# A change to a kernel

A Trainium2 kernel in Tile. Each change is traced through the code before it is run; then its result is given, and at the end why.

## The inputs

From the reference program:

~~~python
D_MODEL = 1024
BATCH = 1
SEQ = 256
DEPTH = 2
N_MEM = 256
HEAD_DIM = 64
ROPE_THETA = 500000.0
ROPE_FRACTION = 4
RMS_EPS = 1e-6
NEG_INF = -1e30
TINY = 1e-20
DSA_HEADS = 8
DSA_IDX_HEADS = 8
DSA_IDX_DIM = 32
DSA_TOPK = 256
DSA_QBLOCK = 128
MOBA_HEADS = 8
MOBA_BLOCK = 256
MOBA_TOPK = 3
MOBA_QBLOCK = 32
NSA_HEADS = 16
NSA_GROUPS = 4
NSA_CMP_LEN = 32
NSA_CMP_STRIDE = 16
NSA_SEL_LEN = 64
NSA_SEL_TOPK = 16
NSA_WINDOW = 512
NSA_QBLOCK = 32
NSA_FORCE = 1e4
MEM_HEADS = 4
MEM_HEAD_DIM = 128
D_FF = ((8 * D_MODEL + 3 * 256 - 1) // (3 * 256)) * 256
AB_SIZES = (DSA_HEADS * HEAD_DIM, HEAD_DIM, HEAD_DIM, DSA_IDX_HEADS * DSA_IDX_DIM, DSA_IDX_DIM, DSA_IDX_HEADS, MOBA_HEADS * HEAD_DIM, MOBA_HEADS * HEAD_DIM, MOBA_HEADS * HEAD_DIM)
AB_WIDTH = sum(AB_SIZES)
AB_MIX_WIDTH = (DSA_HEADS + MOBA_HEADS) * HEAD_DIM
C_SIZES = (NSA_HEADS * HEAD_DIM,) + (NSA_GROUPS * HEAD_DIM,) * 6 + (NSA_HEADS * 3,)
C_WIDTH = sum(C_SIZES)
C_MIX_WIDTH = NSA_HEADS * HEAD_DIM
def setup_inputs(seed=0):
    out = dict(first_inputs(seed))
    for name, value in second_inputs(seed + 1).items():
        if name != "x":
            out[name + "_2"] = value
    return out
def setup_inputs(seed=0):
    import zlib
    import numpy as np
    out = dict(_drawn_inputs(seed))
    spreads = {}
    factors = {'norm_mem': 8.0,
     'norm_mem_src': 8.0,
     'dsa_q_norm': 8.0,
     'dsa_k_norm': 8.0,
     'moba_q_norm': 8.0,
     'moba_k_norm': 6.549,
     'nsa_q_norm': 8.0,
     'nsa_kcmp_norm': 8.0,
     'nsa_ksel_norm': 8.0,
     'nsa_kwin_norm': 8.0,
     'nsa_cmp_pos_k': 8.0,
     'mem_q_norm': 8.0,
     'mem_k_norm': 8.0,
     'norm1_g_2': 3.481,
     'pool_scale_2': 8.0,
     'conv_b_2': 14.545,
     'rg_b_r_2': 44.74,
     'rg_b_i_2': 64.0,
     'norm2_g_2': 12.571,
     'router_group_b_2': 28.091,
     'router_expert_b_2': 44.747,
     'norm_f_g_2': 8.164}
    for name, (base, spread) in spreads.items():
        noise = np.random.default_rng([zlib.crc32(name.encode()), seed]).standard_normal(out[name].shape)
        drawn = base * np.exp(spread * noise) if base else spread * noise
        out[name] = jnp.asarray(drawn.astype(out[name].dtype))
    for name, factor in factors.items():
        out[name] = (out[name] * factor).astype(out[name].dtype)
    return out
~~~

## The kernel

This version passes the check below. Parts that the changes do not touch are left out, as marked.

~~~python
import numpy as np
from contextlib import ExitStack
import concourse.bass as bass
import concourse.tile as tile
from concourse import mybir
FT = mybir.dt.float32
FR = mybir.dt.float32r
BF = mybir.dt.bfloat16
I32 = mybir.dt.int32
AF = mybir.ActivationFunctionType
OP = mybir.AluOpType
AX = mybir.AxisListType
# ... lines 13 to 40 left out
class Kern:
# ... lines 42 to 85 left out
    def _split(self, j, half):
        key, want = self.plan[j]
        if not want:
            if half:
                self.spl[j] = self.rawt.pop(j)
# ... lines 91 to 100 left out
        else:
            self.spl[j][0].t.append(hi)
            self.spl[j][1].t.append(lo)
            self.rawt.pop(j)
    def wget(self, name, idx, r0, nk, c0, n, split=True):
        key = (name, tuple(idx), r0, nk, c0, n)
        if self.dry:
            self.order.append((key, split))
# ... lines 109 to 114 left out
        return self.spl.pop(i)
# ... lines 116 to 150 left out
    def tick(self, us=0.0):
        self.clk += us
        while self.defer and self.defer[0][0] <= self.clk:
            self.defer.pop(0)[1]()
# ... lines 155 to 160 left out
    def flush(self):
        while self.defer:
            due, fn = self.defer.pop(0)
# ... lines 164 to 167 left out
    def fill(self, us):
        end = self.clk + us
        while self.clk < end and self.fillers:
# ... lines 171 to 173 left out
            except StopIteration:
                self.fillers.pop(0)
# ... lines 176 to 178 left out
    def run(self, gen):
        for c in gen:
            self.tick(c)
# ... lines 182 to 195 left out
    def norm_tok(self, xf, outs=None):
# ... lines 197 to 200 left out
        for t in range(2):
# ... lines 202 to 214 left out
            xs.append(o)
# ... lines 216 to 252 left out
    def first_proj(self, xs, hname, specs, epi):
        w = []
        for name, idx, c0, n in specs:
            nk = 8 if n <= 256 else 4
            w.append([(k, self.wget(name, idx, k * 128, nk, c0, n)) for k in range(0, KT, nk)])
# ... lines 258 to 275 left out
    def outp(self, y, xh, xl, name, idx, r0, nk, start, stop, ts=(0, 1), hold=None):
        if hold:
            wh, wl = hold[0]
        else:
            wh, wl = self.wget(name, idx, r0, nk, 0, D)
            if hold is not None:
                hold.append((wh, wl))
# ... lines 283 to 535 left out
    def out_filler(self, name, y, OTh, OTl):
# ... lines 537 to 540 left out
        def add(c):
            self.fillers.append(gen(c, (0, 1) if c < 2 else (0,)))
# ... lines 543 to 545 left out
    def mixer_ab(self):
# ... lines 547 to 595 left out
        F = self.fillers
        F.append(self.proj_x(xT, "ab_w_in", (0,), 0, 512, qk_epi("qa", None, lambda d: self.stack_q(d, 8, lambda h: qaT[:, h:h + 4]))))
        F.append(self.proj_x(xT, "ab_w_in", (0,), 936, 512, qk_epi("qb", None, lambda d: self.stack_q(d, 8, lambda h: qbT[:, h:h + 4]))))
        F.append(self.proj_x(xT, "ab_w_in", (0,), 1448, 512, qk_epi("kb", self.kg["kb"], lambda d: self.stack_k(d, 8, lambda j: kbT[:, j]))))
        F.append(self.proj_x(xT, "ab_w_in", (0,), 1960, 512, v_epi(vb, "vb")))
        self.fill(6.0)
        idx_T()
        self.mem_T(0)
# ... lines 604 to 627 left out
                nc.vector.match_replace(out=work[t], in_to_replace=m8, in_values=work[t], imm_value=SENT)
            self.fill(1.3)
        nc.vector.tensor_scalar(work[1], work[1], SENT, None, op0=OP.is_equal)
        nc.vector.scalar_tensor_tensor(work[0], work[0], SENT, self.diag01, op0=OP.is_equal, op1=OP.mult)
        for t in range(2):
            nc.vector.tensor_scalar(selb[t], work[t], -1.0, -NEG, op0=OP.add, op1=OP.mult)
        K = self
        y = []
        self.need("vb")
        OTh = self.xt.tile([128, 8, S], FR, tag="xth", name="OTh")
        OTl = self.xt.tile([128, 8, S], FR, tag="xtl", name="OTl")
        class Unit:
            def __init__(u, h):
                u.h = h
                u.p, u.e = h // 2, h % 2
            def s(u):
                dsa = u.h < 8
                if dsa:
                    K.need("qa")
                    q, k = qaT[:, u.h, :], kaT[:, :, 0, :]
                else:
                    K.need("qb")
                    K.need("kb")
                    q, k = qbT[:, u.h - 8, :], kbT[:, :, u.h - 8, :]
                b = K.bank("S")
                if dsa:
                    K.mm(b[:, 0:128], K.identb, selb[0], True, False)
                    K.mm(b[:, 128:384], K.identb, selb[1], False, False)
                else:
                    K.mm(b[:, 0:128], K.identb, K.diagb, True, False)
                    K.mm(b[:, 256:384], K.identb, K.diagb, False, False)
                for j in range(2):
                    K.mm(b[:, 0:128], q[:, 0:128], k[:, j, 0:128], False, j == 1)
                for j in range(2):
                    K.mm(b[:, 128:384], q[:, 128:256], k[:, j, :], False, j == 1)
                K.tick(0.6)
                u.nm = K.sm.tile([128, 2], FT, tag="nm", name="nm", bufs=4)
                u.sm = K.sm.tile([128, 2], FT, tag="se", name="se", bufs=4)
                u.P = at.tile([128, 384], FT, tag="P", name="P", bufs=3)
                for t, sl in ((0, slice(0, 128)), (1, slice(128, 384))):
                    nc.vector.tensor_reduce(u.nm[:, t:t + 1], b[:, sl], axis=AX.X, op=OP.max, negate=True)
                for t, sl in ((0, slice(0, 128)), (1, slice(128, 384))):
                    nc.scalar.activation(u.P[:, sl], b[:, sl], AF.Exp, bias=u.nm[:, t:t + 1], accum_out=u.sm[:, t:t + 1])
            def a2(u):
                nc.vector.reciprocal(u.sm, u.sm)
                for t, sl in ((0, slice(0, 128)), (1, slice(128, 384))):
                    nc.vector.tensor_scalar(u.P[:, sl], u.P[:, sl], u.sm[:, t:t + 1], None, op0=OP.mult)
            def b(u):
                b = K.bank("PT")
                for i in range(3):
                    nc.tensor.transpose(b[:, i * 128:(i + 1) * 128], u.P[:, i * 128:(i + 1) * 128], K.ident)
                K.tick(0.33)
                u.PT = at.tile([128, 384], FT, tag="PT", name="PT", bufs=4)
                if u.e:
                    nc.vector.tensor_copy(u.PT, b[:, :384])
                else:
                    nc.scalar.activation(u.PT, b[:, :384], AF.Copy)
            def c(u):
                if not u.e:
                    u0[0] = u
                    return
                O = K.bank("O")
                for k in range(2):
                    for w in (u0[0], u):
                        es = slice(64 * w.e, 64 * w.e + 64)
                        if w.h < 8:
                            v = kvi[:, k, 64:128]
                        else:
                            K.need("vb")
                            v = vb[:, k, (w.h - 8) * 64:(w.h - 7) * 64]
                        if k == 0:
                            K.mm(O[es, 0:256], v, w.PT[:, 0:256], True, False)
                        else:
                            K.mm(O[es, 128:256], v, w.PT[:, 256:384], False, True)
                K.tick(0.75)
                nc.scalar.activation(OTh[:, u.p, :], O[:, :256], AF.Copy)
                nc.vector.tensor_tensor(OTl[:, u.p, :], O[:, :256], OTh[:, u.p, :], op=OP.subtract)
                if u.p % 2:
                    if not y:
                        K.need("vb")
# ... lines 708 to 718 stand in the diff
        kcD = at.tile([128, 4, 2, 16], FT, name="kcD")
        vcS = at.tile([16, 4, 64], FT, name="vcS")
        w2 = at.tile([64, 2, 64], FT, name="w2")
        posT = at.tile([128, 2, 32], FT, tag="PC", name="posT", bufs=2)
        cmpb = at.tile([128, 2, 2, 15], BF, name="cmpb")
        valid = at.tile([128, 2], FT, name="valid")
        ip = at.tile([128, 2, 2, 15], I32, name="ip")
        nc.gpsimd.iota(ip, pattern=[[-128, 2], [0, 2], [16, 15]], base=31, channel_multiplier=-1)
        nc.vector.tensor_scalar(cmpb, ip, 0.0, NEG, op0=OP.is_gt, op1=OP.mult)
        nc.vector.tensor_scalar(valid, ip[:, :, 0, 0], 0.0, None, op0=OP.is_le)
        nc.vector.memset(kcD, 0.0)
        for r in range(2):
            rs = slice(64 * r, 64 * r + 64)
            nc.scalar.dma_start(posT[rs], self.a["cmp_pos"])
        nc.scalar.dma_start(w2, self.a["cmp_w2"])
        qrT = at.tile([128, 16, S], FR, name="qrT")
        kswT = at.tile([128, 2, 4, 2, S], FR, name="kswT")
        vs = at.tile([128, 2, 256], FT, name="vs")
        vw = at.tile([128, 2, 256], FT, name="vw")
        kwt = at.tile([128, 2, 256], FT, tag="P", name="kwt", bufs=3)
        gts = at.tile([128, 2, 48], FT, name="gts")
        cT = [self.wk.tile([128, XW], FR, tag="xs", name="cT", bufs=3) for _ in range(2)]
        def kv_epi(t, b):
            self.stack_q([b], 8, lambda h: cT[h // 4][:, :4 * S].rearrange("p (g n) -> p g n", g=4), (t,), 2.5)
        def cmp_gen(j):
            wh, wl = self.wget("cmp_w1", (j,), 0, 32, 0, 64)
            hb = self.bank("hid")
            for l in range(32):
                rhs = cT[j][:, l:l + 79 * 16 + 1:16]
                self.mm(hb[:64, :80], wh[:, l, :], rhs, l == 0, False)
                self.mm(hb[:64, :80], wl[:, l, :], rhs, False, l == 31)
                if l % 8 == 7:
                    yield 1.0
            hc = at.tile([64, 1], FT, tag="hc", name="hc", bufs=2)
            nc.vector.tensor_copy(hc, hb[:64, 64:65])
            hs = at.tile([64, 64], FT, tag="hs", name="hs", bufs=2)
            nc.scalar.activation(hs, hb[:64, :64], AF.Silu, bias=hc)
            def second():
                ob = self.bank("c2")
                for g in range(4):
                    self.mm(ob[:15, g * 64:(g + 1) * 64], hs[:, g * 16:g * 16 + 15], w2[:, j, :], True, True)
                ov = ob[:15, :256].rearrange("p (g d) -> p g d", g=4)
                if j:
                    nc.scalar.activation(vcS[:15], ov, AF.Copy)
                    done.add("vc")
                    return
                kn = at.tile([16, 4, 2, 64], FT, tag="PC", name="kn", bufs=2)
                nc.scalar.activation(kn[:15, :, 0, :], ov, AF.Copy)
                sq = at.tile([16, 4, 64], FT, tag="PC", name="ksq", bufs=2)
                ss = at.tile([16, 4], FT, name="kss")
                v = kn[:15, :, 0, :]
                nc.vector.tensor_tensor(sq[:15], v, v, op=OP.mult)
                nc.vector.tensor_reduce(ss[:15], sq[:15], axis=AX.X, op=OP.add)
                nc.gpsimd.tensor_scalar(ss[:15], ss[:15], 1.0 / 64, EPS, op0=OP.mult, op1=OP.add)
                nc.gpsimd.tensor_tensor(ss[:15], ss[:15], self.mhalf[:15, :4], op=OP.pow)
                nc.vector.tensor_tensor(v, v, ss[:15, :, None].to_broadcast([15, 4, 64]), op=OP.mult)
                nc.vector.tensor_tensor(v, v, self.kg["kc"][:15, None, :].to_broadcast([15, 4, 64]), op=OP.mult)
                nc.vector.tensor_copy(kn[:15, :, 1, :], v)
                def T():
                    b = self.bank("kcT")
                    for g in range(4):
                        nc.tensor.transpose(b[:, g * 16:g * 16 + 15], kn[:15, g].rearrange("p r d -> p (r d)"), self.ident[:15, :15])
                    bv = b[:, :64].rearrange("p (g n) -> p g n", g=4)
                    for r in range(2):
                        rs = slice(64 * r, 64 * r + 64)
                        nc.vector.tensor_copy(kcD[rs, :, r, :15], bv[rs, :, :15])
                    done.add("kc")
                self.later(4.0, T)
            self.later(1.5, second)
        def k_norm_T(srcs, br, name):
            d = [self.wk.tile([128, 256], FT, tag="kn", name="knt", bufs=4) for t in range(2)]
            self.head_norm(srcs, 4, 64, self.kg[name], d)
            self.rope(d, 4, 64, name)
            def T():
                self.stack_k(d, 4, lambda j: kswT[:, j, :, br, :])
                done.add(name)
            self.later(6.0, T)
        def ks_epi(banks):
            k_norm_T([b[:, :256] for b in banks], 0, "ks")
        def v1_epi(banks):
# ... lines 799 to 833 left out
        self.run(self.proj_x(xT, "nsa_w_in", (0,), 0, 512, q_epi(0)))
        self.run(cmp_gen(0))
        self.run(cmp_gen(1))
        self.run(self.proj_x(xT, "nsa_w_in", (0,), 1536, 256, ks_epi, nk=8))
        self.run(self.proj_x(xT, "nsa_w_in", (0,), 1792, 448, v1_epi))
        self.run(self.proj_x(xT, "nsa_w_in", (0,), 2240, 368, v2_epi))
        F.append(self.proj_x(xT, "nsa_w_in", (0,), 512, 512, q_epi(1)))
# ... lines 841 to 872 left out
                    for e in range(2):
                        c = e * 256 + t * 128
                        nc.tensor.transpose(b[:15, c:c + 128], u.P[:, 2 * t + e, :], K.ident)
                K.tick(0.44)
                PCs[u.p] = at.tile([16, 2, S], FT, tag="PC", name="PC", bufs=2)
                nc.scalar.activation(PCs[u.p][:15], b[:15].rearrange("p (e n) -> p e n", e=2), AF.Copy)
            def c(u):
                pass
        class Unit:
            def __init__(u, h, t):
                u.h, u.t = h, t
                u.p, u.e, u.g = h // 2, h % 2, h // 4
            def s(u):
                K.need("ks")
                K.need("kw")
                t = u.t
                N = 256 if t else 128
                u.N = N
                b = K.bank("S")
                bv = b[:, :2 * N].rearrange("p (r n) -> p r n", r=2)
                K.mm(bv[:, :, N - 128:], K.identb, K.diagb[:, None, :].to_broadcast([128, 2, 128]), True, False)
                for j in range(2):
                    K.mm(bv, qrT[:, u.h, t * 128:(t + 1) * 128], kswT[:, j, u.g, :, 0:N], False, j == 1)
                K.tick(0.55 if t else 0.33)
                u.nm = K.sm.tile([128, 2], FT, tag="nm", name="nm", bufs=4)
                u.sm = K.sm.tile([128, 2], FT, tag="se", name="se", bufs=4)
                u.P = at.tile([128, 2, 256], FT, tag="P", name="P", bufs=3)
                nc.vector.tensor_reduce(u.nm, bv, axis=AX.X, op=OP.max, negate=True)
                for r in range(2):
                    nc.scalar.activation(u.P[:, r, :N], bv[:, r, :], AF.Exp, bias=u.nm[:, r:r + 1], accum_out=u.sm[:, r:r + 1])
            def a2(u):
                nc.vector.reciprocal(u.sm, u.sm)
                nc.vector.tensor_tensor(u.sm, u.sm, gts[:, u.t, 3 * u.h + 1:3 * u.h + 3], op=OP.mult)
                for r, eng in enumerate((nc.vector, nc.gpsimd)):
                    eng.tensor_scalar(u.P[:, r, :u.N], u.P[:, r, :u.N], u.sm[:, r:r + 1], None, op0=OP.mult)
            def b(u):
                if u.t == 0:
                    PTs[u.h] = K.wk.tile([128, XW], FT, tag="xs", name="PT", bufs=3)[:, :768].rearrange("p (r n) -> p r n", r=2)
                pt = PTs[u.h]
                b = K.bank("PT")
                nk = u.N // 128
                for r in range(2):
                    for k in range(nk):
                        c = r * u.N + k * 128
                        nc.tensor.transpose(b[:, c:c + 128], u.P[:, r, k * 128:(k + 1) * 128], K.ident)
                K.tick(0.22 * nk)
                bv = b[:, :2 * u.N].rearrange("p (r n) -> p r n", r=2)
                if u.t == 0:
                    nc.scalar.activation(pt[:, :, 0:128], bv, AF.Copy)
                else:
                    nc.scalar.activation(pt[:, 0, 128:384], bv[:, 0, :], AF.Copy)
                    nc.vector.tensor_copy(pt[:, 1, 128:384], bv[:, 1, :])
            def c(u):
                if not (u.e and u.t):
                    return
                K.need("v")
                K.need("vc")
                pt, pc = (PTs.pop(u.h - 1), PTs.pop(u.h)), PCs.pop(u.p)
                O = K.bank("O")
                gs = slice(u.g * 64, u.g * 64 + 64)
                es = [slice(0, 64), slice(64, 128)]
                for e in range(2):
                    K.mm(O[es[e], 0:256], vcS[:15, u.g, :], pc[:15, e, :], True, False)
                for k in range(2):
                    for r, v in enumerate((vs, vw)):
                        for e in range(2):
                            if k == 0:
                                K.mm(O[es[e], 0:256], v[:, 0, gs], pt[e][:, r, 0:256], False, False)
                            else:
                                K.mm(O[es[e], 128:256], v[:, 1, gs], pt[e][:, r, 256:384], False, r == 1)
                K.tick(2.0)
                nc.scalar.activation(OTh[:, u.p, :], O[:, :256], AF.Copy)
                nc.vector.tensor_tensor(OTl[:, u.p, :], O[:, :256], OTh[:, u.p, :], op=OP.subtract)
                if u.p % 2:
                    if not y:
                        y.append(K.new_y())
                    out_fill(u.p // 2)
        units = []
        for p in range(8):
            units.append(Cmp(p))
# ... lines 953 to 961 stand in the diff
                self.fill(0.5)
            elif self.defer:
                self.flush()
            else:
                raise RuntimeError(name)
    def rep(self, ap, n, w):
        return ap[:, None, :].to_broadcast([128, n, w])
    def mem_T(self, i):
        V = self.nc.vector
        ms = []
        for t in range(2):
            m = self.wk.tile([128, XW], FT, tag="xs", name="memx", bufs=3)
            self.nc.sync.dma_start(m[:, :D], self.a["mem"][0][t * 128:(t + 1) * 128, :])
            V.memset(m[:, D:D + 1], 0.032)
            ms.append(m)
        self.memT = self.split_T(self.norm_tok(ms, ms), f"m{i}")
    def mem_gain(self, i):
        gk = self.tp.tile([128, 128], FT, name=f"mgk{i}")
        self.nc.vector.scalar_tensor_tensor(gk, self.hp[:, 512 + 128 * i:640 + 128 * i], 128.0 ** -0.5,
                                            self.hp[:, 768 + 128 * i:896 + 128 * i], op0=OP.mult, op1=OP.mult)
        return gk
    def mem_kv(self, i):
        nc, mp, V = self.nc, self.mp, self.nc.vector
        kmT = mp.tile([128, 4, S], FT, tag="kmT", name="kmT", bufs=1)
        vm = mp.tile([128, 2, 512], FT, tag="vm", name="vm", bufs=1)
        self.kv = (kmT, vm)
        gk = self.mgk[i]
        hi, lo = self.memT
        def piece(c):
            wh, wl = self.wget("mem_w_kv", (i,), 0, 8, 256 * c, 256)
            b = self.bank("kv")
            for t in range(2):
                ts_ = slice(t * 128, (t + 1) * 128)
                for k in range(8):
                    self.mm3(b[:, t * 256:(t + 1) * 256], hi[:, k, ts_], lo[:, k, ts_], wh[:, k, :], wl[:, k, :], k == 0, k == 7)
                    if k % 4 == 3:
                        yield 1.3
            bs = [b[:, t * 256:(t + 1) * 256] for t in range(2)]
            if c >= 2:
                nc.scalar.activation(vm[:, :, 256 * (c - 2):256 * (c - 1)], b.rearrange("p (t n) -> p t n", t=2), AF.Copy)
                self.done.add(f"mkv{i}{c}")
                return
            d = [self.wk.tile([128, 256], FT, tag="kn", name="mkt", bufs=4) for t in range(2)]
            self.head_norm(bs, 2, 128, gk, d)
            def T():
                b = self.bank("kmT")
                for h in range(2):
                    for t in range(2):
                        o = h * 256 + t * 128
                        nc.tensor.transpose(b[:, o:o + 128], d[t][:, h * 128:(h + 1) * 128], self.ident)
                self.evac(kmT[:, 2 * c:2 * c + 2, :], b.rearrange("p (h n) -> p h n", h=2))
                self.done.add(f"mkv{i}{c}")
            self.later(4.0, T)
        return [piece(c) for c in range(4)]
    def mem_attn(self, i):
        nc, at, K = self.nc, self.at, self
        xs = self.norm_tok(self.xr)
        qT = at.tile([128, 4, S], FT, tag="qmT", name="qmT", bufs=1)
        def q_epi(t, b):
            d = at.tile([128, 512], FT, tag="mq", name="mq", bufs=2)
            self.head_norm([b], 4, 128, None, [d])
            def T():
                b = self.bank("tT")
                for k in range(4):
                    nc.tensor.transpose(b[:, k * 128:(k + 1) * 128], d[:, k * 128:(k + 1) * 128], self.ident)
                self.evac(qT[:, :, t * 128:(t + 1) * 128], b.rearrange("p (k n) -> p k n", k=4))
# ... lines 1028 to 1033 stand in the diff
        y = []
        OTh = at.tile([128, 4, S], FR, tag="mOh", name="mOh", bufs=1)
        OTl = at.tile([128, 4, S], FR, tag="mOl", name="mOl", bufs=1)
        hold = [[], []]
        class Unit:
            def __init__(u, h, t):
                u.h, u.t = h, t
            def s(u):
                K.need(f"mq{i}{u.t}")
                b = K.bank("S")
                K.mm(b[:, :256], qT[:, u.h, u.t * 128:(u.t + 1) * 128], kmT[:, u.h, :], True, True)
                K.tick(0.45)
                u.nm = K.sm.tile([128, 2], FT, tag="nm", name="nm", bufs=4)
                u.sm = K.sm.tile([128, 2], FT, tag="se", name="se", bufs=4)
                u.P = at.tile([128, 256], FT, tag="mP", name="mP", bufs=4)
                nc.vector.tensor_reduce(u.nm[:, :1], b[:, :256], axis=AX.X, op=OP.max, negate=True)
                nc.scalar.activation(u.P, b[:, :256], AF.Exp, bias=u.nm[:, :1], accum_out=u.sm[:, :1])
            def a2(u):
                nc.vector.reciprocal(u.sm[:, :1], u.sm[:, :1])
                nc.vector.tensor_scalar(u.P, u.P, u.sm[:, :1], None, op0=OP.mult)
            def b(u):
                b = K.bank("PT")
                for k in range(2):
                    nc.tensor.transpose(b[:, k * 128:(k + 1) * 128], u.P[:, k * 128:(k + 1) * 128], K.ident)
                K.tick(0.22)
                u.PT = at.tile([128, 256], FT, tag="mPT", name="mPT", bufs=4)
                K.evac(u.PT, b[:, :256])
            def c(u):
                ts_ = slice(u.t * 128, (u.t + 1) * 128)
                O = K.bank("O")
                for k in range(2):
                    K.mm(O[:, :128], vm[:, k, u.h * 128:(u.h + 1) * 128], u.PT[:, k * 128:(k + 1) * 128], k == 0, k == 1)
                K.tick(0.45)
                nc.scalar.activation(OTh[:, u.h, ts_], O[:, :128], AF.Copy)
                nc.vector.tensor_tensor(OTl[:, u.h, ts_], O[:, :128], OTh[:, u.h, ts_], op=OP.subtract)
                if u.h % 2:
                    if not y:
                        y.append(K.new_y())
                    c = u.h // 2
                    K.fillers.append(K.outp(y[0], lambda k: OTh[:, 2 * c + k, :], lambda k: OTl[:, 2 * c + k, :],
                                            "mem_w_o", (i,), 256 * c, 2, c == 0, c == 1, (u.t,), hold[c]))
# ... lines 1075 to 1086 stand in the diff
        def first(t, b):
            sg = at.tile([128, S], FT, tag="fs", name="fs", bufs=2)
            nc.scalar.activation(sg, b[:, :256], AF.Silu)
            nc.vector.tensor_tensor(sg, sg, b[:, 256:], op=OP.mult)
            def T():
                b = self.bank("fT")
                for m in range(2):
                    nc.tensor.transpose(b[:, m * 128:(m + 1) * 128], sg[:, m * 128:(m + 1) * 128], self.ident)
                ts_ = slice(t * 128, (t + 1) * 128)
                bv = b[:, :256].rearrange("p (m n) -> p m n", m=2)
                nc.scalar.activation(hh0[:, :, ts_], bv, AF.Copy)
                nc.vector.tensor_tensor(hl0[:, :, ts_], bv, hh0[:, :, ts_], op=OP.subtract)
            self.later(2.5, T)
        xh, xl = self.first_proj(xs, "hf", [("ffn_w_in", (i,), 0, 256), ("ffn_w_in", (i,), DFF, 256)], first)
        y = self.new_y()
        NG = DFF // 256
        prev = (0, hh0, hl0)
        for j in range(1, NG):
            if True:
                bs = [self.bank("gu"), self.bank("gu")]
                for q in range(2):
                    wh, wl = self.wget("ffn_w_in", (i,), 0, 8, q * DFF + j * 256, 256)
                    for m in range(2):
                        o = bs[m][:, q * 256:(q + 1) * 256]
                        ms = slice(m * 128, (m + 1) * 128)
                        for k in range(8):
                            self.mm3(o, wh[:, k, ms], wl[:, k, ms], xh[:, k, :], xl[:, k, :], k == 0, k == 7)
                        self.tick(2.6)
                hh = at.tile([128, 2, S], FR, tag="fh", name="fh", bufs=2)
                hl = at.tile([128, 2, S], FR, tag="fl", name="fl", bufs=2)
                for m in range(2):
                    sg = at.tile([128, S], FT, tag="fs", name="fs", bufs=2)
                    nc.scalar.activation(sg, bs[m][:, :256], AF.Silu)
                    nc.vector.tensor_tensor(sg, sg, bs[m][:, 256:], op=OP.mult)
                    nc.scalar.activation(hh[:, m, :], sg, AF.Copy)
                    nc.vector.tensor_tensor(hl[:, m, :], sg, hh[:, m, :], op=OP.subtract)
                cur = (j, hh, hl)
            if j == NG - 1:
                two = (prev, cur)
                hold = [[], []]
                for t in range(2):
                    for c, (pj, ph, pl) in enumerate(two):
                        self.run(self.outp(y, lambda k: ph[:, k, :], lambda k: pl[:, k, :], "ffn_w_out", (i,), 256 * pj, 2,
                                           False, c == 1, (t,), hold[c]))
            elif prev is not None:
                pj, ph, pl = prev
                self.run(self.outp(y, lambda k: ph[:, k, :], lambda k: pl[:, k, :], "ffn_w_out", (i,), 256 * pj, 2,
# ... lines 1134 to 1139 stand in the diff
        xh, xl = self.split_T(xs, "hz")
        r_ = at.tile([128, 8, S], FT, tag="r", name="r_")
        T_ = at.tile([128, 8, S], FT, tag="T", name="T_")
        pv = at.tile([128, 9, 8], FT, name="pv")
        nc.sync.dma_start(pv, self.a["chan_params"])
        pw = at.tile([128, 4, 128], FT, name="pw")
        nc.sync.dma_start(pw, self.a["pool_w_t"])
        rw = at.tile([128, 2, 8, 64], FT, name="rw")
        nc.sync.dma_start(rw, self.a["rg_w_t"])
        sp = at.tile([128, 4, 8], FT, name="sp")
        s0, s1, s2, s3 = (sp[:, i, :] for i in range(4))
        lam = pv[:, 7, :]
        V = nc.vector
        V.tensor_scalar(s0, lam, -1.0, None, op0=OP.mult)
        V.tensor_tensor(s1, s0, lam, op=OP.min)
        nc.scalar.activation(s1, s1, AF.Exp)
        V.tensor_scalar(s2, s1, 2.0, None, op0=OP.add)
        V.reciprocal(s2, s2)
        V.tensor_tensor(s1, s1, s2, op=OP.mult)
        V.tensor_tensor(s2, s1, s1, op=OP.mult)
        V.memset(s3, 1.0 / 17)
        for c in (15, 13, 11, 9, 7, 5, 3, 1):
            V.tensor_tensor(s3, s3, s2, op=OP.mult)
            V.tensor_scalar(s3, s3, 1.0 / c, None, op0=OP.add)
        V.tensor_tensor(s3, s3, s1, op=OP.mult)
        V.tensor_scalar(s0, s0, 0.0, None, op0=OP.max)
        V.scalar_tensor_tensor(s0, s3, 2.0, s0, op0=OP.mult, op1=OP.add)
        V.tensor_scalar(s1, s0, 8.0, None, op0=OP.mult)
        V.tensor_scalar(s2, s0, -8.0, None, op0=OP.mult)
        tpos, tneg = s1, s2
        ic = at.tile([128, 4, 16], FT, name="ic")
        nc.gpsimd.iota(ic, pattern=[[0, 4], [1, 16]], base=1, channel_multiplier=0, allow_small_or_imprecise_dtypes=True)
        for g in range(4):
            V.tensor_scalar(ic[:, g, :], ic[:, g, :], float(2 << g), None, op0=OP.min)
        V.reciprocal(ic, ic)
        def wst(name, c0, nk, epi, mh=None, ml=None, per=2):
            mh_, ml_ = (xh, xl) if mh is None else (mh, ml)
            wh, wl = self.wget(name, (0,), 0, nk, c0, per * 128)
            for q in range(per // 2):
                b = self.bank("z")
                for m in range(2):
                    ms = slice((2 * q + m) * 128, (2 * q + m + 1) * 128)
                    for k in range(nk):
                        self.mm3(b[:, m * 256:(m + 1) * 256], wh[:, k, ms], wl[:, k, ms], mh_[:, k, :], ml_[:, k, :],
                                 k == 0, k == nk - 1)
                    self.tick(0.325 * nk)
                epi(q, b)
        v2 = lambda b: b.rearrange("p (m n) -> p m n", m=2)
        xc = at.tile([128, 8, S], FT, tag="xc", name="xc")
        i_ = at.tile([128, 8, S], FT, tag="i", name="i_")
        ul = at.tile([128, 8, 3 + S], FT, tag="ul", name="ul")
        V.memset(ul[:, :, 0:3], 0.0)
        def conv(c):
            for m in (2 * c, 2 * c + 1):
                o = xc[:, m, :]
                V.tensor_scalar(o, ul[:, m, 0:S], pv[:, 0, m:m + 1], pv[:, 4, m:m + 1], op0=OP.mult, op1=OP.add)
                for j in range(1, 4):
                    V.scalar_tensor_tensor(o, ul[:, m, j:j + S], pv[:, j, m:m + 1], o, op0=OP.mult, op1=OP.add)
        def gates(c):
            for m in (2 * c, 2 * c + 1):
                b = self.bank("rg")
                for j in range(2):
                    for e in range(2):
                        es = slice(64 * e, 64 * e + 64)
                        self.mm(b[es, j * 256:(j + 1) * 256], rw[es, j, m, :], xc[es, m, :], True, True)
                self.tick(1.0)
                nc.scalar.activation(r_[:, m, :], b[:, :256], AF.Sigmoid, bias=pv[:, 5, m:m + 1])
                nc.scalar.activation(i_[:, m, :], b[:, 256:], AF.Sigmoid, bias=pv[:, 6, m:m + 1])
                nc.scalar.activation(T_[:, m, :], r_[:, m, :], AF.Tanh, scale=tpos[:, m:m + 1])
        for c in range(4):
            def epi(q, b, c=c):
                nc.scalar.activation(ul[:, 2 * c:2 * c + 2, 3:], v2(b), AF.Copy)
                conv(c)
            wst("w_in_2", 512 + 256 * c, 8, epi)
            if c:
                gates(c - 1)
        w4 = lambda t: t[:, :D].rearrange("p (g n) -> p g n", g=4)
        u = w4(wk.tile([128, XW], FT, tag="xs", name="pu", bufs=3))
        for c in range(2):
            def epi(q, b, c=c):
# ... lines 1220 to 1294 left out
        def out2(q, ts=(0, 1), hold=None):
            self.run(self.outp(y, lambda k: mh[:, 2 * q + k, :], lambda k: ml[:, 2 * q + k, :],
# ... lines 1297 to 1601 left out
def layout(inputs):
# ... lines 1603 to 1610 left out
    rows.append(np.concatenate([I["pool_scale_2"][0]] * 2))
# ... lines 1612 to 1633 left out
~~~

## The check

Each version is built for the chip and then run in the instruction-level simulator with its race detector on. The run must end, and the outputs must be finite and agree with the reference within bounds. A version can fail by a data race, a semaphore race, a deadlock, NaN or inf, wrong values, a read of memory that it has not written, or a refusal by the build. The simulator fills memory that was never written with NaN and refuses most reads of bytes that still belong to an earlier tile. Tile gives a tile its slot at its first write; tiles of one tag take their slots in the order in which the code first writes them, while other ready work may be reordered; a deadlock over slots is found when the kernel is built.

## Change 1, to the kernel above

~~~diff
--- before.py
+++ after.py
@@ -708,11 +708,13 @@
                         y.append(K.new_y())
                     out_fill(u.p // 2)
         out_fill = self.out_filler("ab_w_out", y, OTh, OTl)
-        F += self.mem_kv(0)
+        pieces = self.mem_kv(0)
+        F += pieces[:3]
         u0 = [None]
         self.pipe([Unit(h) for h in range(16)])
         self.fill_all()
         self.resid(y[0])
+        self.run(pieces[3])
     def mixer_nsa(self):
         nc, at, K, F, done = self.nc, self.at, self, self.fillers, self.done
         xs = self.norm_tok(self.xr)
@@ -953,9 +955,11 @@
             for e in range(2):
                 units += [Unit(2 * p + e, 0), Unit(2 * p + e, 1)]
         out_fill = self.out_filler("nsa_w_out", y, OTh, OTl)
+        F.append(self.kv_late[1])
         self.pipe(units, 0.26, 0.26)
         self.fill_all()
         self.resid(y[0])
+        self.run(self.kv_late[2])
     def need(self, name):
         while name not in self.done:
             if self.fillers:
@@ -1028,6 +1032,8 @@
                 self.done.add(f"mq{i}{t}")
             self.later(5.0, T)
         self.first_proj(xs, "hm", [("mem_w_q", (i,), 0, 512)], q_epi)
+        if i == 0:
+            self.mem_T(1)
         for c in range(4):
             self.need(f"mkv{i}{c}")
         kmT, vm = self.kv
@@ -1075,12 +1081,11 @@
         self.pipe([Unit(h, t) for t in range(2) for h in range(4)])
         self.fill_all()
         self.resid(y[0])
+        if i == 0:
+            self.kv_late = self.mem_kv(1)
+            self.run(self.kv_late.pop(0))
     def ffn(self, i):
         nc, at = self.nc, self.at
-        if i == 0:
-            self.mem_T(1)
-            for p in self.mem_kv(1):
-                self.run(p)
         xs = self.norm_tok(self.xr)
         hh0 = at.tile([128, 2, S], FR, tag="fh", name="fh", bufs=2)
         hl0 = at.tile([128, 2, S], FR, tag="fl", name="fl", bufs=2)
@@ -1134,6 +1139,8 @@
                                    pj == 0, False))
             prev = cur
         self.resid(y)
+        if i == 0:
+            self.run(self.kv_late[0])
     def block2(self):
         nc, at, wk = self.nc, self.at, self.wk
         xs = self.norm_tok(self.xr)
~~~

### Trace

1. The diff, hunk by hunk.
- Hunk 1 (`mixer_ab`): pieces 0 to 2 of `mem_kv(0)` stay fillers; piece 3 runs after `self.resid(y[0])`. Touches `vm[:, :, 256:512]`, bank "kv", weight `mem_w_kv` columns 768:1024, `memT`.
- Hunk 2 (`mixer_nsa`): `kv_late[1]` becomes a filler, `kv_late[2]` runs after `resid`. Touches `vm` of layer 1 and `memT`.
- Hunk 3 (`mem_attn`): for i == 0, `self.mem_T(1)` moves here, after `first_proj(xs, "hm", ...)`. Touches tag "xs" (bufs=3), the tiles of `split_T`, and the name `self.memT`.
- Hunk 4: at the end of `mem_attn(0)`, `mem_kv(1)` is called and its piece 0 runs; the block at the head of `ffn(0)` goes. Touches tags "kmT" and "vm" (bufs=1), "kn" (bufs=4).
- Hunk 5 (`ffn`): for i == 0, `kv_late[0]` runs after `resid(y)`.

2. Indices of `kv_late`. `mem_kv(1)` returns `[piece(0), piece(1), piece(2), piece(3)]`. `pop(0)` removes piece 0 and leaves `[1, 2, 3]`. So `kv_late[0]` in `ffn(0)` is piece 1, `kv_late[1]` is piece 2, `kv_late[2]` is piece 3. Pieces 0 and 1 write `kmT[:, 0:2]` and `kmT[:, 2:4]`; pieces 2 and 3 write `vm[:, :, 0:256]` and `vm[:, :, 256:512]`. Every piece is placed once and none is skipped, with the layer order mixer_ab, mem_attn(0), ffn(0), mixer_nsa, mem_attn(1). The driver that fixes this order is left out.

3. Is `vm` of layer 0 complete before `mem_attn(0)` reads it? `run` drains piece 3: k = 0..7 for t = 0 and 1, then the `activation` into `vm[:, :, 256:512]` and `self.done.add("mkv03")`. The loop `self.need(f"mkv{i}{c}")` for c = 0..3 comes before the Units; head 3 reads `vm[:, k, 384:512]`, inside that write. A deferred `T` of pieces 0 or 1 that is still pending would be forced by `need`, which calls `flush` when no filler is left. All four quarters are written first.

4. Names overwritten early. `mem_T(1)` reassigns `self.memT` in `mem_attn(0)`; the layer 0 pieces hold `hi, lo = self.memT` captured in `mem_kv(0)`, and all four generators are exhausted by then. `kmT, vm = self.kv` is read in `mem_attn(0)` before `mem_kv(1)` reassigns `self.kv` at its end. In `mem_attn(1)` it yields the layer 1 pair. Each name points at the right tile.

5. Single slots "kmT" and "vm". The new `kmT` is first written by piece 0's `T`, deferred by `later(4.0, T)`, after every Unit of `mem_attn(0)` has issued its `K.mm(b[:, :256], qT..., kmT[:, u.h, :])`. The new `vm` is first written in `mixer_nsa`. The readers of the old tiles all precede these writes in code order, so the slots free without a cycle. The two "kn" tiles of piece 0 are read by its `T` early in `ffn(0)`; those of piece 1 are read 4.0 clock units into `mixer_nsa`, before `ks_epi`, which follows several projections. At most four are live against bufs=4.

6. Tag "xs" at the new place of `mem_T(1)`. `xs = self.norm_tok(self.xr)` makes two tiles, whose tag is left out. `mem_T` then writes two `memx` tiles and normalises them in place (`norm_tok(ms, ms)`). If the first two are also "xs", four tiles meet three slots: the second `memx` takes the slot of `xs[0]`, whose readers sit inside `first_proj`, earlier in code. That wait ends. The Units of `mem_attn` use "mP" and "mPT", not "xs".

7. Lifetime of `memT` for layer 1. This is the large change. Before, `split_T(..., "m1")` was written at the head of `ffn(0)` and all four pieces read it at once; the tiles were dead before `norm_tok(self.xr)`. After, they are written in `mem_attn(0)` and the last read, `hi[:, k, ts_]` in piece 3, comes after `resid` of `mixer_nsa`. Which tiles of the same tag are written in between? The body of `split_T` and the pool `self.xt` are left out. The printed lines show `split_T` returning a hi/lo pair indexed `[:, k, 0:256]` for k = 0..7, the shape `[128, 8, S]` of `OTh` and `OTl` on `self.xt` with tags "xth" and "xtl"; `first_proj` takes a name in the same manner ("hm", "hf") and returns `xh, xl` of that shape. The name argument of `split_T` serves as a tile name or a tag; the printed lines do not decide it.

8. Count of live hi tiles of that shape, in the passing code.
- mixer_ab: `xT`, `m0`, `OTh`. The line `self.need("vb")` stands directly before the allocation of `OTh`, and the first write of `OTh[:, 0, :]` follows units that needed "qa"; units 8 on need "qb", "kb". The fillers qa, qb, kb, vb run in order, so after `need("vb")` every reader of `xT` has been issued. `xT` is dead when `OTh` is written, and the live count is two: `m0` and `OTh`. That placement of `need("vb")` fits a tag with two slots.
- mem_attn: `hm` alone, since `mOh` has its own tag.
- ffn(0): `m1`, then `hf`.
- mixer_nsa: `xT`, then `OTh`; `q_epi(1)` stays a filler reading `xT` while units for the first heads proceed.

9. The same count after the change.
- mem_attn(0): `m0` (last read by piece 3, already issued), `hm`, `m1`. `m1` takes a freed slot.
- ffn(0): `m1` and `hf`, two.
- mixer_nsa: `m1`, `xT`, `OTh`. With two slots, `OTh` takes the slot of `xT` once its readers finish. The last reader is `proj_x(xT, ..., 512, 512, q_epi(1))`, a filler. The first `OTh` write is `c` of `Unit(1, 1)`, the fifth unit, behind `need("v")` and `need("vc")`. With two fills of 0.26 per step, does the projection finish issuing before it? Besides these, `need("ks")` and `need("kw")` in `Unit.s` stand between, and any other `need` between is in lines left out. If it does not, the `OTh[:, 0, :]` write waits on matmuls written later in the code. Those matmuls need only weights and a bank, and ready work may be reordered, so the wait alone is no cycle; a cycle needs a further tie, such as their weight or bank slot being held by, or coming in its tag's order behind, work that depends on `OTh`. The weight tiles of the open projection were fetched before, and `out_fill(0)` is queued behind it in `F`.

10. Strict rotation is the other suspicion: were slots handed round in turn, `xT` of `mixer_nsa` would wait on `m1`, whose last reader, piece 3, follows `resid`. Slots come from a free pool at first write, and `hf` is free by then, so `xT` need not wait on `m1`.

11. PSUM and weights. Piece 2 holds bank "kv" across four yields among the NSA units, as layer 0 pieces already do among the AB units; Tile orders the bank's accesses, and the rotation in `bank` is left out. Inside the bank t = 0 ends at k = 7 before t = 1 starts, so no two groups are open. `wget` order is recorded by the `dry` pass from the same code, so it follows the moves. No new instruction form or tile appears; only lifetimes grow.

12. Weighing. Steps 2 to 6, 10 and 11 close on printed lines. No stale read, race or wrong value follows from them. The riskiest new access is piece 3's read of `hi`/`lo` after `resid` in `mixer_nsa`, which holds `m1` across two blocks; the capture `hi, lo = self.memT` closes the data side, and step 9 keeps the count workable even at two slots. A slot deadlock found at build remains possible on unseen lines and ranks first among faults. The forecast is a pass.

Verdict before the run: it passes the check (chance of passing: 62 in 100).

### Result

The version passed the check.

## Why change 1 passed

A near version read memory that it had not written, or went out of bounds:

~~~text
RuntimeError: Attempt to read data for sbuf tensor kmT_2131 (id: 348) accessed memory that's potentially conflicting with
  - kmT_1086 (line 989, 
~~~

From that version to this one:

~~~diff
--- before.py
+++ after.py
@@ -1035,5 +1035,4 @@
         if i == 0:
             self.mem_T(1)
-            pieces = self.mem_kv(1)
         for c in range(4):
             self.need(f"mkv{i}{c}")
@@ -1084,6 +1083,6 @@
         self.resid(y[0])
         if i == 0:
-            self.run(pieces[0])
-            self.kv_late = pieces[1:]
+            self.kv_late = self.mem_kv(1)
+            self.run(self.kv_late.pop(0))
     def ffn(self, i):
         nc, at = self.nc, self.at
~~~

The easiest place to break is the name `self.kv`. Calling `mem_kv(i)` at once creates `kmT` and `vm` (tags "kmT" and "vm", bufs=1) and runs `self.kv = (kmT, vm)`; only the `piece` bodies are deferred. `mem_attn` reads `kmT, vm = self.kv` after its `need` loop. The rule comes from the code: that read must precede the next layer's `mem_kv` call. The passing version places `self.kv_late = self.mem_kv(1)` after `self.resid(y[0])`, when the Units already hold the layer 0 pair.

The near version had `pieces = self.mem_kv(1)` above the `need` loop. `need(f"mkv{i}{c}")` for i = 0 was still met by the layer 0 pieces, but `self.kv` already named the layer 1 pair. The score matmul reading `kmT[:, u.h, :]` then addressed a tile whose first writer, the `T` of piece 0, comes only after `self.run(pieces[0])` at the end of the function. The message fits: a read of `kmT_2131` conflicting with `kmT_1086`, two tiles of the name `kmT`, likely the layer 1 tile and the layer 0 tile whose bytes still filled the single slot. The message does not name the reading instruction. The simulator pass settles nothing about the chip; that is not run.

The trace in hindsight. Step 4 decided it: `kmT, vm = self.kv` is read before `mem_kv(1)` reassigns `self.kv`, the exact order the near version broke. Step 5 closed the single slots. Steps 6 to 9 rested on left-out lines: the tags in `norm_tok` and `split_T`, the pool `self.xt`, and a two-slot count guessed from `need("vb")`. Step 2 rested on the unseen driver, step 5 on the unseen timing of `later`, step 11 on the unseen `bank`. The pass settles that holding `memT` of layer 1 until `kv_late[2]` gives no slot deadlock or space refusal; it does not reveal the tags or slot count.

To carry over. When a call that creates tiles and rebinds a shared name such as `self.kv` is moved earlier, check that every reader meant for the previous tiles takes the name before the rebinding; a per-layer `need` flag does not check which tile the name points to.
